# A change to a kernel

A Trainium2 kernel in raw Bass. Each change is traced through the code before it is run; then its result is given, and at the end why.

## The inputs

From the reference program:

~~~python
D_MODEL = 2048
BATCH = 1
SEQ = 256
DEPTH = 1
HEAD_DIM = 128
N_ATT_HEADS = 8
N_KV_GROUPS = 2
HEADS_PER_GROUP = N_ATT_HEADS // N_KV_GROUPS
ATT_WIDTH = N_ATT_HEADS * HEAD_DIM
KV_WIDTH = N_KV_GROUPS * HEAD_DIM
N_CONV_GROUPS = 8
CONV_WIDTH = N_CONV_GROUPS * HEAD_DIM
MIX_WIDTH = ATT_WIDTH + CONV_WIDTH
N_MIX_GROUPS = N_ATT_HEADS + N_CONV_GROUPS
N_BRANCH = 3
CMP_BLOCK = 32
CMP_STRIDE = 16
CMP_HIDDEN = 512
SLC_BLOCK = 64
N_SELECT = 16
WINDOW = 512
Q_BLOCK = 128
CONV_K = 3
PEER_HEADS = 8
N_KEYS = 128
N_EXPERTS = N_KEYS * N_KEYS
PEER_QDIM = 256
PEER_HALF = PEER_QDIM // 2
PEER_TOPK = 16
TOKEN_CHUNK = 128
ALPHA = (2.0 * DEPTH) ** 0.25
BETA = (8.0 * DEPTH) ** -0.25
LN_EPS = 1e-5
RMS_EPS = 1e-6
NEG_INF = -1e30
FORCE_BONUS = 1e4
SPLIT_SIZES = (ATT_WIDTH, KV_WIDTH, KV_WIDTH, KV_WIDTH, KV_WIDTH, KV_WIDTH, KV_WIDTH,
               N_ATT_HEADS * N_BRANCH, CONV_WIDTH, CONV_WIDTH, CONV_WIDTH)
IN_WIDTH = sum(SPLIT_SIZES)
def setup_inputs(seed: int = 0) -> dict:
    key = jax.random.key(seed)
    ks = jax.random.split(key, 24)
    L, D = DEPTH, D_MODEL
    nrm = lambda k, shape, sc: jax.random.normal(k, shape, jnp.float32) * sc
    col_scale = np.concatenate([
        np.ones(ATT_WIDTH), np.ones(KV_WIDTH), np.full(KV_WIDTH, BETA), np.ones(KV_WIDTH),
        np.full(KV_WIDTH, BETA), np.ones(KV_WIDTH), np.full(KV_WIDTH, BETA),
        np.ones(N_ATT_HEADS * N_BRANCH), np.full(CONV_WIDTH, BETA), np.ones(CONV_WIDTH),
        np.ones(CONV_WIDTH)]).astype(np.float32)
    return {
        'x': nrm(ks[0], (BATCH, SEQ, D), 1.0),
        'w_in': nrm(ks[1], (L, D, IN_WIDTH), D ** -0.5) * jnp.asarray(col_scale),
        'cmp_k_pos': nrm(ks[2], (L, CMP_BLOCK, HEAD_DIM), 0.1),
        'cmp_k_w1': nrm(ks[3], (L, CMP_BLOCK * HEAD_DIM, CMP_HIDDEN), (CMP_BLOCK * HEAD_DIM) ** -0.5),
        'cmp_k_b1': nrm(ks[4], (L, CMP_HIDDEN), 0.01),
        'cmp_k_w2': nrm(ks[5], (L, CMP_HIDDEN, HEAD_DIM), CMP_HIDDEN ** -0.5),
        'cmp_v_pos': nrm(ks[6], (L, CMP_BLOCK, HEAD_DIM), 0.1),
        'cmp_v_w1': nrm(ks[7], (L, CMP_BLOCK * HEAD_DIM, CMP_HIDDEN), (CMP_BLOCK * HEAD_DIM) ** -0.5),
        'cmp_v_b1': nrm(ks[8], (L, CMP_HIDDEN), 0.01),
        'cmp_v_w2': nrm(ks[9], (L, CMP_HIDDEN, HEAD_DIM), CMP_HIDDEN ** -0.5),
        'conv_w': nrm(ks[10], (L, CONV_K, CONV_WIDTH), 0.5),
        'head_norm_g': 1.0 + nrm(ks[11], (L, MIX_WIDTH), 0.02),
        'w_out': nrm(ks[12], (L, MIX_WIDTH, D), BETA * MIX_WIDTH ** -0.5),
        'ln1_g': 1.0 + nrm(ks[13], (L, D), 0.02),
        'ln1_b': nrm(ks[14], (L, D), 0.01),
        'w_query': nrm(ks[15], (L, D, PEER_HEADS * PEER_QDIM), D ** -0.5),
        'sub_keys': nrm(ks[16], (L, PEER_HEADS, 2, N_KEYS, PEER_HALF), PEER_HALF ** -0.5),
        'expert_u': nrm(ks[17], (L, N_EXPERTS, D), D ** -0.5),
        'expert_v': nrm(ks[18], (L, N_EXPERTS, D), BETA),
        'ln2_g': 1.0 + nrm(ks[19], (L, D), 0.02),
        'ln2_b': nrm(ks[20], (L, D), 0.01),
    }
def setup_inputs(seed=0):
    import zlib
    import numpy as np
    out = dict(_drawn_inputs(seed))
    spreads = {}
    factors = {'cmp_k_pos': 3.051, 'cmp_k_b1': 31.207, 'cmp_v_b1': 2.96, 'ln2_g': 8.508, 'ln2_b': 16.746}
    for name, (base, spread) in spreads.items():
        noise = np.random.default_rng([zlib.crc32(name.encode()), seed]).standard_normal(out[name].shape)
        drawn = base * np.exp(spread * noise) if base else spread * noise
        out[name] = __import__('jax').numpy.asarray(drawn.astype(out[name].dtype))
    for name, factor in factors.items():
        out[name] = (out[name] * factor).astype(out[name].dtype)
    return out
~~~

## The kernel

This version passes the check below. Parts that the changes do not touch are left out, as marked.

~~~python
import concourse.bass as bass
from concourse import mybir
F32 = mybir.dt.float32
F32R = mybir.dt.float32r
BF16 = mybir.dt.bfloat16
U32 = mybir.dt.uint32
I32 = mybir.dt.int32
ALU = mybir.AluOpType
ACT = mybir.ActivationFunctionType
AX = mybir.AxisListType
P = 128
D = 2048
SEQ = 256
KC = D // P
HD = 128
NH, NG = 8, 2
R = NH // NG
ATT_W = NH * HD
CONV_W = 1024
KV0 = ATT_W
GATE0 = KV0 + 6 * 256
U0 = GATE0 + 3 * NH
B0 = U0 + CONV_W
C0 = B0 + CONV_W
NCMP = (SEQ - 32) // 16 + 1
CHID = 512
NKEY = 128
TOPK = 16
NU = 16
# ... lines 30 to 36 stand in the diff
PE_PICKS = V0_PICKS + TOPK
RD = 8
SPLIT = TOPK * NU - 12
HALF = D // 2
FD = 32
ROWS = (NKEY - FD) * NKEY
SUM0_AT = 8
G_TOK = 8
# ... lines 45 to 57 stand in the diff
TCOL = (slice(0, P), slice(P + 2, SEQ + 2))
JOBS = [(0, (0,)), (1, (0,)), (0, (1,)), (1, (1,))] + [(h, (0, 1)) for h in range(2, PH)]
QBANK = (4, 2)
SBANK = (7, 6)
ALPHA = 2.0 ** 0.25
SCALE = HD ** -0.5
LN_EPS = 1e-5
RMS_EPS = 1e-6
MASKED = 1e30
SLOPES = [2.0 ** (-8.0 * (h + 1) / NH) for h in range(NH)]
RING = 6
TILES = 22
KORD = [[0, 1, 2, 3, 8, 9, 10, 11, 4, 5, 6, 7, 12, 13, 14, 15]] + [list(range(KC))] * 3
def item_table():
    order = [("T", t, c) for t in range(2) for c in range(8)]
    for t in range(2, 10):
        for c in range(8):
            order += [("C", 8 * (t - 2) + c), ("T", t, c)]
    order += [("T", t, c) for t in range(10, TILES) for c in range(8)]
    order += [("O", j, i) for j in range(4) for i in range(KC)]
    return order
ORDER = item_table()
ITEM = {key: n for n, key in enumerate(ORDER)}
N_ITEMS = len(ORDER)
def T(t, c):
    return ITEM["T", t, c]
def C(q):
    return ITEM["C", q]
def O(j, i):
    return ITEM["O", j, i]
def done(t):
    return T(t, 7) + 1
def chunk_end(n):
    return T(n // 2, 4 * (n % 2) + 3) + 1 if n < 2 * TILES else O((n - 2 * TILES) // 4, 4 * (n % 4) + 3) + 1
def chunk_loads(n):
    return n // 4 + (n % 4 >= 2)
def kind_of(t):
    return ("c", "c", "K", "V", "Q", "Q", "C", "U", "B", "C", "U", "B", "K", "V", "Q", "Q", "C", "U", "B", "C", "U", "B")[t]
def evicted(t):
    act_tiles = [i for i in range(TILES) if kind_of(i) in "KVQC"]
    dve_tiles = [i for i in range(TILES) if kind_of(i) in "cUB"]
    return ("acc_act", act_tiles.index(t) + 1) if t in act_tiles else ("acc_dve", dve_tiles.index(t) + 1)
TAP_AT = {7: ((8, 2), (8, 3), (8, 4)), 10: ((12, 0), (12, 2), (12, 3)), 17: ((19, 0), (19, 2), (19, 3)),
          20: ((21, 5), (21, 6), (21, 7))}
def build(nc, x, w_in, cmp_k_pos, cmp_k_w1, cmp_k_b1, cmp_k_w2, cmp_v_pos, cmp_v_w1, cmp_v_b1, cmp_v_w2,
          conv_w, head_norm_g, w_out, ln1_g, ln1_b, w_query, sub_keys, expert_u, expert_v, ln2_g, ln2_b, out):
# ... lines 104 to 120 left out
    K = 1024
# ... lines 122 to 196 left out
    wst = at("wst", [P, FD, 2, P], F32, oc + 96 * K)
    wo_ring = at("wo_ring", [P, 4, 4, 512], F32, o_ring)
    wq_ring = [at(f"wq_ring{i}", [P, 4, 4, 512], F32, (oc + 64 * K, oc + 32 * K)[i]) for i in range(2)]
    scores = at("scores", [P, 2, PH, 2, NKEY], F32, oc + 112 * K)
# ... lines 201 to 209 left out
    rs2 = rtmp("rs2", [P, 2, NKEY])
# ... lines 211 to 219 left out
    gb = rtmp("gb", [2, 2, 2 * NKEY])
    o_lo = top[0]
    w_lo = at("w_lo", [P, RING, 512], F32R)
    eid = at("eid", [P, NU, TOPK], U32, o_lo)
    b_val = at("b_val", [P, NU, TOPK], F32, o_lo + 1 * K)
    b_id = at("b_id", [P, 2, NU, TOPK], F32, o_lo + 2 * K)
    u_dot = at("u_dot", [P, NU, TOPK], F32, o_lo + 4 * K)
    gate = at("gate", [P, NU, TOPK], F32, o_lo + 5 * K)
    n_max = at("n_max", [P, NU], F32, o_lo + 6 * K)
    g_sum = at("g_sum", [P, NU], F32, o_lo + 6 * K + 64)
    g_inv = at("g_inv", [P, NU], F32, o_lo + 6 * K + 128)
# ... lines 231 to 238 left out
    hot1 = at("hot1", [P, 2, G_TOK, FD], F32, o_lo + 9 * K + 512)
    hot2 = at("hot2", [P, 2, G_TOK, NKEY], F32, oc + 56 * K)
# ... lines 241 to 247 left out
    x_slot = [at(f"x_slot{i}", [P, D], F32, o_u + 8 * K * i) for i in range(RX)]
    v_slot = [at(f"v_slot{i}", [P, D], F32, v_home[i]) for i in range(RV)]
    d_slot = x_slot + [u_slot[(TOPK * NU - RU + i) % RU] for i in range(RU)]
# ... lines 251 to 257 left out
    iota_key = at("iota_key", [P, NKEY], F32)
    iota_row = at("iota_row", [P, FD], F32)
# ... lines 260 to 270 left out
    names = """s_ident s_const s_small s_cw2 s_skeys s_lnrow s_ln2row s_out
# ... lines 272 to 276 left out
        row3_ok var_ok std_ok mean_ok st_mm stT_ok yt_mm hT_act hT_dve h1_ok t1_mm s_lnb
        sk_mm sk_ok wq_used q_mm qp_ok gb_mm gb_ok score_mm score_ok
        ids_ok exp_ok dots_done gelu_ok coef_ok diag_ok v_used v_dve eps2_ok var2_ok std2_ok
        h2_mm h2_ok ut_mm ut_ok xs_mm xa_ok weight_ok t0_part part_ok v_scaled v_left pick_mm pick_ok hot_ok key_ok dense_mm dense_ok dense_used t0_sum t1_sum t1_left final_ok""".split()
    S = {n: nc.alloc_semaphore(n) for n in names}
# ... lines 282 to 288 left out
    s_xu = [nc.alloc_semaphore(f"s_xu{i}") for i in range(RX)]
# ... lines 290 to 309 left out
        before = [m for m in range(n) if JOBS[m][0] % 2 == JOBS[n][0] % 2]
# ... lines 311 to 313 left out
    def query_done(n):
        h, ts = JOBS[n]
        if h % 2 and 1 in ts:
            return "wq_used", 2 * h + 2
        return "q_mm", sum(1 for g, us in JOBS[:n + 1] if not (g % 2 and 1 in us))
    block_cm = nc.Block()
    block = block_cm.__enter__()
    @block.sync
    def _(sp):
        def load_x(q):
            sp.dma_start(xh[:, :, 512 * q:512 * q + 512], x_v[:, :, 512 * q:512 * q + 512]).then_inc(s_x[q], 16)
        def load_tile(n):
            t, hh = divmod(n, 2)
            g, kind = (t - 2) // 10, kind_of(t)
            rows = slice(8 * hh, 8 * hh + 8)
            if n >= 4:
                sp.wait_ge(S["lo_done"], chunk_end(n - 4))
            if kind in "KV":
                for b in range(2):
                    sp.dma_start(w_ring[:, n % 4, :, 128 * b:128 * b + 128], kv_v["KV".index(kind), g, b][:, rows, :]
                                 ).then_inc(s_w[n % 4], 16)
                return
            col = KV0 + 256 * t if t < 2 else (0, 0, 0, 256, C0, U0, B0, C0 + 256, U0 + 256, B0 + 256)[(t - 2) % 10] + 512 * g
            for m in range(2):
                sp.dma_start(w_ring[:, n % 4, 4 * m:4 * m + 4, :], win_v[:, 8 * hh + 4 * m:8 * hh + 4 * m + 4, col:col + 256]
                             ).then_inc(s_w[n % 4], 16)
        for n in range(2):
            for m in range(2):
                load_x(2 * n + m)
                sp.dma_start(w_ring[:, n, 4 * m:4 * m + 4, :], win_v[:, 8 * n + 4 * m:8 * n + 4 * m + 4, KV0:KV0 + 256]
                             ).then_inc(s_wh[2 * n + m], 16)
        for n in range(2, 2 * TILES):
            load_tile(n)
        def load_wq(j, q):
            for n in range(2):
                sp.dma_start(wq_ring[j % 2][:, q, 2 * n:2 * n + 2, :],
                             wq_v[:, 4 * q + 2 * n:4 * q + 2 * n + 2, 512 * j:512 * j + 512]
                             ).then_inc((s_wa, s_wb)[j % 2][q], 16)
        for j in range(4):
            for r in range(4):
                sp.wait_ge(S["lo_done"], chunk_end(2 * TILES + 4 * j + r - 4))
                k = KORD[j][4 * r]
                for m in range(2):
                    sp.dma_start(wo_ring[:, r, 2 * m:2 * m + 2, :],
                                 wout_v[:, k + 2 * m:k + 2 * m + 2, 512 * j:512 * j + 512]).then_inc(s_w[r], 16)
                if j == 2:
                    sp.wait_ge(S["sk_mm"], 4)
# ... lines 361 to 385 stand in the diff
            elif f < RD:
                sp.wait_ge(S["dots_done"], TOPK * NU - RD + f + 1)
            else:
                sp.wait_ge(S["dense_used"], f - RD + 1)
            first = ROWS + NKEY * f
            sp.dma_start(d_slot[f % RD][:, :], expert_v[0][first:first + NKEY, :]).then_inc(s_d[f % RD], 16)
        sp.wait_ge(S["dots_done"], TOPK * NU)
        for row, src in ((ln2g_sb, ln2_g), (ln2b_sb, ln2_b)):
            sp.dma_start(row[:, :], src.partition_broadcast(P).rearrange("p a d -> p (a d)")
                         ).then_inc(S["s_ln2row"], 16)
        sp.wait_ge(S["final_ok"], 1)
        last = TOPK * NU - 1
        sp.wait_ge(s_v[last % RV], 16 * (last // RV + 1))
        sp.dma_start(out_v[:, 0, :], y0[:, :]).then_inc(S["s_out"], 16)
        for q in range(4):
            sp.wait_ge(S["final_ok"], q + 2)
            sp.dma_start(out_v[:, 1, 512 * q:512 * q + 512], xh[:, 1, 512 * q:512 * q + 512]).then_inc(S["s_out"], 16)
        sp.wait_ge(S["s_out"], 16 * 5)
    @block.gpsimd
    def _(pool):
        nc.gpsimd.memset(ident[:, :], 0.0)
        pool.drain()
        nc.gpsimd.affine_select(out=ident[:, :], in_=ident[:, :], compare_op=ALU.not_equal, fill=1.0,
                                base=0, pattern=[[-1, P]], channel_multiplier=1).then_inc(S["s_ident"], 1)
        small = [
            (prow[40:72, :], cmp_k_pos[0]),
            (prow[72:104, :], cmp_v_pos[0]),
            (prow[0:24, :], conv_w[0].rearrange("j (b c) -> (j b) c", c=P)),
            (prow[24:40, :], head_norm_g[0].rearrange("(b c) -> b c", c=P)),
            (lnrow[0:16, :], ln1_g[0].rearrange("(b c) -> b c", c=P)),
            (lnrow[16:32, :], ln1_b[0].rearrange("(b c) -> b c", c=P)),
            (b1row[0:1, 0, :], cmp_k_b1),
            (b1row[0:1, 1, :], cmp_v_b1),
        ]
        for dst, src in small:
            pool.dma_start(dst, src).then_inc(S["s_small"], 16)
        nc.gpsimd.memset(blk_hl[:, :, :, 30:32].bitcast(F32), 0.0)
        nc.gpsimd.memset(gw_hl[:, :, 24:32].bitcast(F32), 0.0)
        nc.gpsimd.memset(ones[:, :], 1.0 / HD)
        nc.gpsimd.memset(onerow[:, :], 1.0)
        nc.gpsimd.memset(eps[:, 0:1], RMS_EPS)
        nc.gpsimd.memset(eps[:, 1:2], LN_EPS)
# ... lines 428 to 434 left out
        nc.gpsimd.iota(iota_key[:, :], [[1, NKEY]], base=0, channel_multiplier=0, **kw)
        nc.gpsimd.iota(iota_row[:, :], [[1, FD]], base=NKEY - FD, channel_multiplier=0, **kw)
# ... lines 437 to 462 left out
            load_w1(i)
        for kv in range(2):
            pool.dma_start(w2[:, kv, :, :], (cmp_k_w2, cmp_v_w2)[kv][0].rearrange("(m p) d -> p m d", p=P)
                           ).then_inc(S["s_cw2"], 16)
        for i in range(8, 32):
            load_w1(i)
        pool.wait_ge(S["lo_done"], C(63) + 1)
        pool.dma_start(ln_g[:, :], ln1_g.partition_broadcast(P).rearrange("p a d -> p (a d)")).then_inc(S["s_lnrow"], 16)
        pool.wait_ge(S["slot_used"], done(21))
        pool.dma_start(skeys[:, :, :], sub_keys[0].rearrange("h c n d -> n (h c) d")).then_inc(S["s_skeys"], 16)
        def gather_u(n, k):
            m = TOPK * n + k
            if k == 0:
                pool.wait_ge(S["ids_ok"], n + 2 if n else 1)
            if m == 8:
                pool.wait_ge(S["ids_ok"], 2)
            if 2 <= m <= 5:
                pool.wait_ge(S["t1_mm"], m - 1)
            if m >= RU:
                pool.wait_ge(S["dots_done"], m - RU + 1)
            nc.gpsimd.indirect_dma_start(out=u_slot[m % RU][:, :], out_offset=None, in_=expert_u[0],
                                         in_offset=bass.IndirectOffsetOnAxis(ap=eid[:, n, k:k + 1], axis=0),
                                         bounds_check=ROWS - 1, oob_is_err=False).then_inc(s_u[m % RU], 16)
        def gather_v(n, k):
            m = TOPK * n + k
            if m == 0:
                pool.wait_ge(S["wq_used"], 12)
            if m == EARLY_V:
                pool.wait_ge(S["wq_used"], 16)
            if RV <= m < PE_PICKS + RV:
                pool.wait_ge(S["v_used"], m - RV + 1)
            if m >= PE_PICKS + RV:
                pool.wait_ge(S["v_dve"], m - RV - PE_PICKS + 1)
                if m - RV >= SPLIT:
                    pool.wait_ge(S["v_left"], m - RV - SPLIT + 1)
            src = bass.IndirectOffsetOnAxis(ap=eid[:, n, k:k + 1], axis=0)
            nc.gpsimd.indirect_dma_start(out=v_slot[m % RV][:, :], out_offset=None, in_=expert_v[0], in_offset=src,
                                         bounds_check=ROWS - 1, oob_is_err=False).then_inc(s_v[m % RV], 16)
        for m in range(TOPK * AHEAD):
            gather_u(m // TOPK, m % TOPK)
            if m == TOPK * AHEAD - 9:
                for k in range(EARLY_V):
# ... lines 505 to 511 stand in the diff
                while sent < TOPK * NU:
                    gather_u(sent // TOPK, sent % TOPK)
                    sent += 1
            gather_v(m // TOPK, m % TOPK)
    @block.tensor
    def _(pe):
        def t_slot(t, c):
            n = T(t, c)
            pe.wait_ge(S["lo_done"], n + 1)
            r = n % RING
            for kk in range(2):
                k = 2 * c + kk
                for b in range(2):
                    o = bank[t % 2][:, 256 * b:256 * b + 256]
                    half = slice(128 * b, 128 * b + 128)
                    if kind_of(t) != "V":
                        w = slice(256 * kk + 128 * b, 256 * kk + 128 * b + 128)
                        pairs = ((w_hi[:, r, w], act_hi[:, k, :]), (w_hi[:, r, w], act_lo[:, k, :]),
                                 (w_lo[:, r, w], act_hi[:, k, :]))
                    else:
                        w = slice(256 * kk, 256 * kk + 256)
                        pairs = ((act_hi[:, k, half], w_hi[:, r, w]), (act_hi[:, k, half], w_lo[:, r, w]),
                                 (act_lo[:, k, half], w_hi[:, r, w]))
                    for i, (st, mv) in enumerate(pairs):
                        ins = nc.tensor.matmul(o, st, mv, start=(k == 0 and b == 0 and i == 0),
                                               stop=(k == KC - 1 and i == 2), skip_group_check=True)
            ins.then_inc(S["slot_used"], 1)
        def transpose_unit(u):
            if u % 2 == 0:
                pe.wait_ge(s_x[u // 2], 16)
            if u >= 4:
                pe.wait_ge(S["tr_lo"], u - 3)
            for kk in range(2):
                for t in range(2):
                    col = 128 * (2 * u + kk)
                    ins = nc.tensor.transpose(bank[4 + u % 4][:, 256 * kk + 128 * t:256 * kk + 128 * t + 128],
                                              xh[:, t, col:col + 128], ident[:, :])
            ins.then_inc(S["tr_done"], 1)
        def c_slot(q):
            n = C(q)
            kv, j = divmod(q, 32)
            acc = bank[(2, 4)[kv]]
# ... lines 554 to 655 left out
        def t1_item(i):
            ins = nc.tensor.matmul(bank[1][:, :], mixr[:, i, :], wo_ring[:, i // 4, i % 4, :], start=(i == 0),
                                   stop=(i == KC - 1))
            if i % 4 == 3:
                ins.then_inc(S["t1_mm"], 1)
# ... lines 661 to 665 left out
        def query_mm(n, c, k):
# ... lines 667 to 674 left out
            if h % 2 and 1 in ts:
                if c and k % 4 == 3:
                    ins.then_inc(S["wq_used"], 1)
# ... lines 678 to 839 left out
        def pick_transposes(t):
            pe.wait_ge(S["weight_ok"], PH * (t + 1))
            units = slice(PH * t, PH * t + PH)
# ... lines 843 to 845 left out
        def dense_rows(t, b):
            g = NG_T * t + b
# ... lines 848 to 851 left out
                pe.wait_ge(S["dense_ok"], g - 1)
            for i in range(G_TOK):
                ins = nc.tensor.matmul(bank[4 * t + g % 2][:, FD * i:FD * i + FD], hot2[:, g % 2, i, :], hot1[:, g % 2, i, :],
                                       start=True, stop=True, skip_group_check=True)
            ins.then_inc(S["dense_mm"], 1)
        def dense_mm(t, f):
            for q in range(4):
                ins = nc.tensor.matmul(bank[(4 if t == 0 else 0) + q][:, :], wst[:, f, t, :], d_slot[f % RD][:, 512 * q:512 * q + 512],
                                       start=(f == 0), stop=(f == FD - 1 and (t == 0 or q >= 2)))
                if f == FD - 1 and (t == 0 or q >= 2):
                    ins.then_inc(S[("t0_sum", "t1_sum")[t]], 1)
            if t and f < FD - RD:
                ins.then_inc(S["dense_used"], 1)
        def sums_back(t):
            src = (sum0, sum1)[t]
            for c in range(KC):
                nc.tensor.matmul(bank[(4, 0)[t] + c // 4][:, P * (c % 4):P * (c % 4) + P], src[:, c, :], ident[:, :],
                                 is_transpose=True, start=False, stop=False, skip_group_check=True)
        def h_transposes(i):
            t, c0 = divmod(4 * i, KC)
            if i >= 2:
                pe.wait_ge(S["h2_ok"], i - 1)
            for c in range(4):
                ins = nc.tensor.transpose(bank[i % 2][:, P * c:P * c + P], xh[:, t, P * (c0 + c):P * (c0 + c) + P], ident[:, :])
            ins.then_inc(S["h2_mm"], 1)
        def u_transposes(j):
            i, g = divmod(j, 4)
            if g == 0:
                pe.wait_ge(s_xu[i % RX], 16 * (i // RX + 1))
            if j >= 2:
                pe.wait_ge(S["ut_ok"], j - 1)
            for c in range(4):
                ins = nc.tensor.transpose(bank[j % 2][:, P * c:P * c + P],
                                          x_slot[i % RX][:, 512 * g + P * c:512 * g + P * c + P], ident[:, :])
            ins.then_inc(S["ut_mm"], 1)
        def u_dots(j):
            i, g = divmod(j, 4)
            pe.wait_ge(S["ut_ok"], j + 1)
            if g == 0 and i:
                pe.wait_ge(S["xa_ok"], i)
            for c in range(4):
                ins = nc.tensor.matmul(bank[2][:, 0:SEQ], uT[:, j % 2, c, :], hT2[:, 4 * g + c, :],
# ... lines 894 to 914 stand in the diff
                dense_rows(0, m - BUILD0_AT)
            if m == V0_PICKS:
                for c in range(KC):
                    ins = nc.tensor.matmul(bank[4 + c // 4][:, P * (c % 4):P * (c % 4) + P], xh[:, 0, P * c:P * c + P],
                                           ident_a[:, :], start=False, stop=True, skip_group_check=True)
                ins.then_inc(S["t0_part"], 1)
                pe.wait_ge(S["dense_ok"], NG_T)
            if m == V0_PICKS + 2:
                pe.wait_ge(S["part_ok"], 1)
                pick_transposes(1)
            if m >= BUILD1_AT:
                dense_rows(1, m - BUILD1_AT)
            pe.wait_ge(S["v_scaled"], m + 1)
            for c in range(KC):
                ins = nc.tensor.matmul(bank[(4 if n < PH else 0) + c // 4][:, P * (c % 4):P * (c % 4) + P],
# ... lines 930 to 935 stand in the diff
        pe.wait_ge(S["part_ok"], 2)
        for f in range(FD):
            if f == SUM0_AT:
                sums_back(0)
                sums_back(1)
            pe.wait_ge(s_d[f % RD], 16 * (f // RD + 1))
            dense_mm(0, f)
            dense_mm(1, f)
        pe.wait_ge(S["diag_ok"], 1)
        for m in range(SPLIT, TOPK * NU):
            if m == SPLIT + 6:
                pe.wait_ge(S["v_dve"], SPLIT - PE_PICKS)
                for q in range(2):
                    nc.tensor.matmul(bank[q][:, :], ident[:, :], xh[:, 1, 512 * q:512 * q + 512], start=False, stop=False)
            pe.wait_ge(s_v[m % RV], 16 * (m // RV + 1))
            for q in range(2):
                ins = nc.tensor.matmul(bank[q][:, :], diag[:, m % TOPK, :], v_slot[m % RV][:, 512 * q:512 * q + 512],
                                       start=False, stop=(m == TOPK * NU - 1))
                if m == TOPK * NU - 1:
                    ins.then_inc(S["t1_left"], 1)
            if m < TOPK * NU - 1:
                ins.then_inc(S["v_left"], 1)
    @block.scalar
    def _(act):
        at_item = [0]
        def hi_to(end):
            while at_item[0] < end:
                n = at_item[0]
                key = ORDER[n]
                if key[0] == "C":
                    if key[1] % 2 == 0:
                        act.wait_ge(s_w1[key[1] // 2 % 5], 16 * (key[1] // 10 + 1))
                elif key[0] == "T" and n < 8:
                    if n % 2 == 0:
                        act.wait_ge(s_wh[n // 2], 16)
                elif key[2] % 4 == 0:
                    m = 2 * key[1] + key[2] // 4 if key[0] == "T" else 2 * TILES + 4 * key[1] + key[2] // 4
                    act.wait_ge(s_w[m % 4], 32 * chunk_loads(m))
                if n >= RING:
                    act.wait_ge(S["slot_used"], n - RING + 1)
                nc.scalar.activation(w_hi[:, n % RING, :], raw_item(n), ACT.Copy).then_inc(S["hi_done"], 1)
                at_item[0] += 1
# ... lines 978 to 1184 left out
        def score_out(n):
# ... lines 1186 to 1188 left out
                act.wait_ge(S["h1_ok"], 1)
            nc.scalar.activation(scores[:, ts[0]:ts[-1] + 1, h, :, :],
                                 bview(SBANK[h % 2], 2, 2, NKEY)[:, ts[0]:ts[-1] + 1, :, :], ACT.Copy
                                 ).then_inc(S["score_ok"], 1)
        row_out(0, 12, 14, 3, 4)
        root_of(0)
        query_out(0)
        stats_out(0, 6)
        gb_out(0)
        score_out(0)
        def expo_gate(n):
            act.wait_ge(S["ids_ok"], n + 2)
            nc.scalar.activation(b_val[:, n, :], b_val[:, n, :], ACT.Exp, bias=n_max[:, n:n + 1],
                                 scale=lnrs[:, n // PH:n // PH + 1], accum_out=g_sum[:, n:n + 1]).then_inc(S["exp_ok"], 1)
        def gelu_unit(n):
            act.wait_ge(S["dots_done"], TOPK * (n + 1))
            nc.scalar.activation(u_dot[:, n, :], u_dot[:, n, :], ACT.Gelu_apprx_tanh).then_inc(S["gelu_ok"], 1)
        def scaled(m):
            n, k = divmod(m, TOPK)
            if k == 0:
                act.wait_ge(S["coef_ok"], n + 1)
            act.wait_ge(s_v[m % RV], 16 * (m // RV + 1))
            nc.scalar.activation(v_slot[m % RV][:, :], v_slot[m % RV][:, :], ACT.Copy, scale=gate[:, n, k:k + 1]
                                 ).then_inc(S["v_scaled"], 1)
        def sums_out(t):
            act.wait_ge(*((S["t0_part"], 1), (S["v_used"], PE_PICKS))[t])
            for q in range(4):
                ins = nc.scalar.activation((sum0, sum1)[t][:, 4 * q:4 * q + 4, :].rearrange("p c t -> p (c t)"),
                                           bank[(4, 0)[t] + q][:, :], ACT.Copy)
            ins.then_inc(S["part_ok"], 1)
        def root(t):
            act.wait_ge(S["var2_ok"], t + 1)
            nc.scalar.activation(l2rs[:, t:t + 1], l2mv[:, t, 1:2], ACT.Sqrt, bias=eps2[:, 0:1]
                                 ).then_inc(S["std2_ok"], 1)
        query_out(1)
        gb_out(1)
        score_out(1)
        for j in range(4):
            row_out(1, 4 * j, 4 * j + 4, j % 2, 6 + j)
        root_of(1)
        stats_out(1, 0)
        for n in range(2, len(JOBS)):
            query_out(n)
# ... lines 1232 to 1240 stand in the diff
                nc.scalar.activation(pickT[:, 0, 1, :], bank[6][:, P:2 * P], ACT.Copy, scale=-1.0)
            nc.scalar.activation(pickT[:, t, :, :].rearrange("p a t -> p (a t)"), bank[(3, 6)[t]][:, 0:3 * P], ACT.Copy
                                 ).then_inc(S["pick_ok"], 1)
        def key_rows(b):
            g = NG_T + b
            act.wait_ge(S["dense_mm"], g - 1)
            for i in range(G_TOK):
                nc.scalar.activation(hot2[:, g % 2, i, :], iota_key[:, :], ACT.Abs,
                                     bias=pickT[:, 0, 1, G_TOK * b + i:G_TOK * b + i + 1])
            act.drain()
            nc.scalar.activation(hot2[:, g % 2, :, :], hot2[:, g % 2, :, :], ACT.Relu, bias=iota_key[:, 1:2], scale=-1.0
                                 ).then_inc(S["key_ok"], 1)
        def h_out(i):
            t, c0 = divmod(4 * i, KC)
            act.wait_ge(S["h2_mm"], i + 1)
            nc.scalar.activation(hT2[:, c0:c0 + 4, P * t:P * t + P], bview(i % 2, 4, P), ACT.Copy).then_inc(S["h2_ok"], 1)
        def u_out(j):
            act.wait_ge(S["ut_mm"], j + 1)
            nc.scalar.activation(uT[:, j % 2, :, :], bview(j % 2, 4, P), ACT.Copy).then_inc(S["ut_ok"], 1)
        def u_gelu(i):
            act.wait_ge(S["xs_mm"], i + 1)
            if i in XIDS:
                act.wait_ge(S["ids_ok"], XIDS[i])
            nc.scalar.activation(wst[:, XORD[i], :, :].rearrange("p a t -> p (a t)"), bank[2][:, 0:SEQ], ACT.Gelu_apprx_tanh
                                 ).then_inc(S["xa_ok"], 1)
# ... lines 1266 to 1294 stand in the diff
                picks_out(1)
            if m >= BUILD1_AT and (m - BUILD1_AT) % 2 == 0:
                if m == BUILD1_AT:
                    act.drain()
                key_rows(m - BUILD1_AT + 1)
        for b in range(PE_PICKS - BUILD1_AT, NG_T):
            if b % 2 == 0:
                key_rows(b + 1)
        sums_out(1)
        for n in (14, 15):
            gelu_unit(n)
        act.wait_ge(S["coef_ok"], NU)
        act.wait_ge(S["dense_used"], SUM0_AT + 1)
        for k in range(SPLIT % TOPK, TOPK):
            ins = nc.scalar.activation(diag[:, k, :], ident[:, :], ACT.Copy, scale=gate[:, NU - 1, k:k + 1])
        ins.then_inc(S["diag_ok"], 1)
        for t in range(2):
            root(t)
    @block.vector
    def _(dve):
        V = nc.vector
        at_item = [0]
        def lo_to(end):
            while at_item[0] < end:
                n = at_item[0]
                dve.wait_ge(S["hi_done"], n + 1)
                V.tensor_tensor(w_lo[:, n % RING, :], raw_item(n), w_hi[:, n % RING, :].bitcast(F32), ALU.subtract
                                ).then_inc(S["lo_done"], 1)
                at_item[0] += 1
        def transpose_lo(u):
            dve.wait_ge(S["tr_hi"], u + 1)
            V.tensor_tensor(act_lo[:, 2 * u:2 * u + 2, :], bview(4 + u % 4, 2, SEQ),
                            act_hi[:, 2 * u:2 * u + 2, :].bitcast(F32), ALU.subtract).then_inc(S["tr_lo"], 1)
        def blocks(kv):
            dve.wait_ge(S["slot_used"], done(kv))
            for g in range(NG):
                for hh in range(2):
                    src = bank[kv][:, 256 * g + 16 * hh:256 * g + 16 * hh + 240].rearrange("p (n s) -> p s n", s=16)
                    add = params[:, 40 + 32 * kv + 16 * hh:56 + 32 * kv + 16 * hh].unsqueeze(2).to_broadcast([P, 16, NCMP])
                    V.tensor_tensor(blk[:, 16 * hh:16 * hh + 16, 15 * g:15 * g + 15], src, add, ALU.add)
            dve.drain().then_inc(S["blk_raw"], 1)
            dve.drain().then_inc(S["acc_dve"], 1)
        def blocks_lo(kv):
# ... lines 1338 to 1439 left out
        for t in range(2, TILES):
            for c in range(8):
                lo_to(T(t, c))
                first = 2 if t < 10 else 5
                if t > 2 and c == first and kind_of(t - 1) == "U":
# ... lines 1445 to 1449 left out
                if t > 2 and c == first and kind_of(t - 1) == "B":
# ... lines 1451 to 1570 left out
        def first_ids():
# ... lines 1572 to 1605 left out
            V.scalar_tensor_tensor(eid[:, 0, 0:8], b_id[:, 0, 0, 0:8], float(NKEY), b_id[:, 1, 0, 0:8], ALU.mult, ALU.add
                                   ).then_inc(S["ids_ok"], 1)
        def ids(n):
            t, h = divmod(n, PH)
            if 1 <= n < PH:
# ... lines 1611 to 1656 left out
            V.scalar_tensor_tensor(eid[:, n, new], b_id[:, 0, n, new], float(NKEY), b_id[:, 1, n, new], ALU.mult, ALU.add
                                   ).then_inc(S["ids_ok"], 1)
        def dot(n, k):
            m = TOPK * n + k
            dve.wait_ge(s_u[m % RU], 16 * (m // RU + 1))
            V.scalar_tensor_tensor(u_slot[m % RU][:, :], u_slot[m % RU][:, :], 1.0, xh[:, n // PH, :], ALU.mult, ALU.mult,
# ... lines 1663 to 1668 left out
        def gates_of(n):
            dve.wait_ge(S["gelu_ok"], n + 1)
            dve.drain()
            V.tensor_scalar(kept[:, :], b_id[:, 0, n, :], float(NKEY - FD), -1.0, ALU.is_lt, ALU.mult)
# ... lines 1673 to 1676 left out
        def hot_rows(t, b):
            g = NG_T * t + b
# ... lines 1679 to 1684 left out
            V.tensor_tensor(hot1[:, g % 2, :, :], iota_row[:, :].unsqueeze(1).to_broadcast([P, G_TOK, FD]),
                            row.to_broadcast([P, G_TOK, FD]), ALU.is_equal)
            if t == 0 or b % 2 == 0:
                V.tensor_tensor(hot2[:, g % 2, :, :], iota_key[:, :].unsqueeze(1).to_broadcast([P, G_TOK, NKEY]),
                                key.to_broadcast([P, G_TOK, NKEY]), ALU.is_equal)
            dve.drain()
            V.tensor_tensor(hot1[:, g % 2, :, :], hot1[:, g % 2, :, :], coef.to_broadcast([P, G_TOK, FD]), ALU.mult
# ... lines 1692 to 1694 left out
        def weigh(t, b):
            g = NG_T * t + b
            if b == 0:
                dve.wait_ge(S["xa_ok"], FD)
            dve.wait_ge(S["dense_mm"], g + 1)
            cols = wst[:, :, t, G_TOK * b:G_TOK * b + G_TOK]
            V.tensor_tensor(cols, bview(4 * t + g % 2, G_TOK, FD).rearrange("p t f -> p f t"), cols, ALU.mult
                            ).then_inc(S["dense_ok"], 1)
        def add_row(m):
            n, k = divmod(m, TOPK)
            dve.wait_ge(s_v[m % RV], 16 * (m // RV + 1))
            V.scalar_tensor_tensor(xh[:, 1, :], v_slot[m % RV][:, :], gate[:, n, k:k + 1], xh[:, 1, :], ALU.mult, ALU.add)
            dve.drain().then_inc(S["v_dve"], 1)
        def add_right(m):
            n, k = divmod(m, TOPK)
            dve.wait_ge(s_v[m % RV], 16 * (m // RV + 1))
            V.scalar_tensor_tensor(xh[:, 1, HALF:D], v_slot[m % RV][:, HALF:D], gate[:, n, k:k + 1], xh[:, 1, HALF:D],
                                   ALU.mult, ALU.add)
            dve.drain().then_inc(S["v_dve"], 1)
        def stats_of(t):
            dve.drain()
            V.bn_aggr(l2mv[:, t, :], l2st[:, t, :, :])
            dve.drain().then_inc(S["var2_ok"], 1)
        def root_inverse(t):
            dve.wait_ge(S["std2_ok"], t + 1)
            V.reciprocal(l2rs[:, t:t + 1], l2rs[:, t:t + 1])
            dve.drain()
        V.memset(eps2[:, :], LN_EPS).then_inc(S["eps2_ok"], 1)
        first_ids()
        dve.wait_ge(S["s_lnb"], 16)
        token_major(0, 1)
        ids(0)
        for n in range(NU):
            for k in range(TOPK):
                dot(n, k)
                if n == NU - 1:
                    dve.drain()
                if (n, k) == (0, 1):
                    dve.wait_ge(S["t1_mm"], 4)
                    last_row(1)
                    mean_of(1)
                if (n, k) in IDS_AT:
                    ids(IDS_AT[n, k])
                if (n, k) == (0, 8):
                    inverse_std(1)
                    dve.wait_ge(S["yt_mm"], 9)
# ... lines 1741 to 1752 stand in the diff
                    hot_rows(0, HOT0_AT[m])
                if m in WEIGH0_AT:
                    weigh(0, WEIGH0_AT[m])
                if m in HOT1_AT:
                    hot_rows(1, HOT1_AT[m])
        for b in range(len(HOT1_AT), NG_T):
            hot_rows(1, b)
        for b in (NG_T - 2, NG_T - 1):
            weigh(1, b)
        V.tensor_scalar(xh[:, 1, :], xh[:, 1, :], ALPHA, None, ALU.mult)
        dve.drain()
        for m in range(PE_PICKS, TOPK * NU):
            if m == PE_PICKS + TOPK:
                for u in (NU - 2, NU - 1):
                    gates_of(u)
            if m == TOPK * NU - 10:
                for q in range(4):
                    dve.wait_ge(S["t0_sum"], q + 1)
                    V.bn_stats(l2st[:, 0, q, :], bank[4 + q][:, :])
                stats_of(0)
            if m == TOPK * NU - 8:
                dve.wait_ge(S["s_ln2row"], 32)
                root_inverse(0)
                V.scalar_tensor_tensor(y0[:, :], psum_all[:, 4:8, :].rearrange("p a b -> p (a b)"), l2mv[:, 0, 0:1],
                                       ln2g_sb[:, :], ALU.subtract, ALU.mult)
                dve.drain()
                V.scalar_tensor_tensor(y0[:, :], y0[:, :], l2rs[:, 0:1], ln2b_sb[:, :], ALU.mult, ALU.add
                                       ).then_inc(S["final_ok"], 1)
            if m == TOPK * NU - 3:
                dve.wait_ge(S["t1_sum"], 2)
                V.tensor_tensor(xh[:, 1, HALF:D], xh[:, 1, HALF:D], psum_all[:, 2:4, :].rearrange("p a b -> p (a b)"), ALU.add)
                dve.drain()
            if m < SPLIT:
                add_row(m)
            else:
                add_right(m)
        for q in (2, 3, 0, 1):
            if q < 2:
                dve.wait_ge(S["t1_left"], q + 1)
            V.bn_stats(l2st[:, 1, q, :], xh[:, 1, 512 * q:512 * q + 512] if q >= 2 else bank[q][:, :])
        stats_of(1)
        root_inverse(1)
        for q in range(4):
# ... lines 1796 to 1802 left out
_INS = ['x', 'w_in', 'cmp_k_pos', 'cmp_k_w1', 'cmp_k_b1', 'cmp_k_w2', 'cmp_v_pos', 'cmp_v_w1', 'cmp_v_b1',
        'cmp_v_w2', 'conv_w', 'head_norm_g', 'w_out', 'ln1_g', 'ln1_b', 'w_query', 'sub_keys', 'expert_u',
# ... lines 1805 to 1820 left out
~~~

## The check

Each version is built for the chip and then run in the instruction-level simulator with its race detector on. The run must end, and the outputs must be finite and agree with the reference within bounds. A version can fail by a data race, a semaphore race, a deadlock, NaN or inf, wrong values, a read of memory that it has not written, or a refusal by the build. The simulator fills memory that was never written with NaN and refuses most reads of bytes that still belong to an earlier tile. The race detector takes semaphore waits and drains, with what follows from them, as order. Queue order serves between TensorE's matmuls and transposes, except in the row-tile case below; on another engine it does not order a compute instruction's write after an earlier compute instruction's read, whatever the distance. It also counts as data races, when nothing orders them, two engines on one PSUM bank and 32-partition quadrant, reads included; two matmuls from different row tiles of one tiling mode into one bank and quadrant; and two Pool instructions in which different Q7 cores both read or both write the same 16 partitions, the cores being counted from each operand's start partition. A wait on an engine's compute instruction covers its earlier compute instructions. Most reads of SBUF or PSUM bytes last written under another tensor's name are refused, padding included.

## Change 1, to the kernel above

~~~diff
--- before.py
+++ after.py
@@ -30,7 +30,7 @@
 RU = 6
 RX = 2
 RV = 6
-AHEAD = 4
+AHEAD = 3
 EARLY_V = 4
 PH = 8
 V0_PICKS = TOPK * PH
@@ -45,13 +45,14 @@
 NG_T = P // G_TOK
 XORD = [*range(8), *range(16, 32), *range(8, 16)]
 XIDS = {8: PH + 1, 24: NU + 1, **{16 + i: PH + 2 + i for i in range(PH)}}
-X_FIRST = 16
-BUILD0_AT = V0_PICKS - NG_T
+X_FIRST = 20
+BUILD0_AT = V0_PICKS - NG_T - 2
 PICKS0_AT = BUILD0_AT - 8
 BUILD1_AT = V0_PICKS + 5
-IDS_AT = {(0, 4): 1, **{divmod(17 + 19 * (n - 2) // 2, TOPK): n for n in range(2, NU)}}
-UNIT_AT = {(64 * (n - 3) + 4) // 5 + 4: n for n in range(4, 13)}
-HOT0_AT = {198 + 5 * b // 4: b for b in range(NG_T)}
+IDS_AT = {(0, 4): 1, **{divmod(17 + 9 * (n - 2) if n < PH else 74 + 19 * (n - PH) // 2, TOPK): n for n in range(2, NU)}}
+UNIT_AT = {80 * n // 7 - 13: n for n in range(2, 14)}
+EXPO1_AT = 76
+HOT0_AT = {199 + 13 * b // 10: b for b in range(NG_T)}
 WEIGH0_AT = {max(HOT0_AT) + 2 + i: NG_T - 2 + i for i in range(2)}
 HOT1_AT = {14 * TOPK + 5 + 3 * b // 2: b for b in range(NG_T)}
 HTW = SEQ + 2
@@ -361,25 +362,27 @@
                     sp.wait_ge(S["y_conv"], 4)
                     sp.wait_ge(S["norm_mm"], 8)
                     load_wq(0, r)
+        def load_x_block(i):
+            first = ROWS + NKEY * XORD[i]
+            sp.dma_start(x_slot[i % RX][:, :], expert_u[0][first:first + NKEY, :]).then_inc(s_xu[i % RX], 16)
         sp.wait_ge(S["slot_used"], O(3, 7) + 1)
         load_wq(1, 0)
         load_wq(1, 2)
         sp.wait_ge(S["slot_used"], N_ITEMS)
         sp.dma_start(ln_b[:, :], ln1_b.partition_broadcast(P).rearrange("p a d -> p (a d)")).then_inc(S["s_lnb"], 16)
         load_wq(1, 1)
+        sp.wait_ge(S["t1_mm"], 4)
+        for i in range(RX):
+            load_x_block(i)
         sp.wait_ge(S["h1_ok"], 1)
         load_wq(1, 3)
         for j in range(2, 4):
             for q in range(4):
                 sp.wait_ge(S["wq_used"], 4 * (j - 2) + q + 1)
                 load_wq(j, q)
-        sp.wait_ge(S["wq_used"], 12)
-        sp.wait_ge(S["t1_mm"], 4)
-        for i in range(FD):
-            if i >= RX:
-                sp.wait_ge(S["ut_mm"], 4 * (i - RX + 1))
-            first = ROWS + NKEY * XORD[i]
-            sp.dma_start(x_slot[i % RX][:, :], expert_u[0][first:first + NKEY, :]).then_inc(s_xu[i % RX], 16)
+        for i in range(RX, FD):
+            sp.wait_ge(S["ut_mm"], 4 * (i - RX + 1))
+            load_x_block(i)
         for f in range(FD):
             if f < RX:
                 sp.wait_ge(S["ut_mm"], 4 * (FD - RX + f + 1))
@@ -505,7 +508,7 @@
                     gather_v(0, k)
         sent = TOPK * AHEAD
         for m in range(EARLY_V, TOPK * NU):
-            while sent < min(TOPK * NU, TOPK * AHEAD + (m + 1) * 5 // 4):
+            while sent < min(TOPK * NU, TOPK * AHEAD + (m + 1) * 7 // 5):
                 gather_u(sent // TOPK, sent % TOPK)
                 sent += 1
             if m == PE_PICKS:
@@ -894,21 +897,20 @@
                                        start=(g == 0 and c == 0), stop=(g == 3 and c == 3))
             if g == 3:
                 ins.then_inc(S["xs_mm"], 1)
-        def u_step(j):
-            if j < 4 * FD:
-                u_transposes(j)
-            if 0 < j <= 4 * FD:
-                u_dots(j - 1)
         pe.wait_ge(S["h1_ok"], 1)
         pe.wait_ge(S["score_ok"], len(JOBS))
         for i in range(2 * KC // 4):
             h_transposes(i)
         pe.wait_ge(S["h2_ok"], 2 * KC // 4)
         for j in range(X_FIRST):
-            u_step(j)
+            u_transposes(j)
+            if j:
+                u_dots(j - 1)
         for m in range(PE_PICKS):
             n, k = divmod(m, TOPK)
-            u_step(X_FIRST + m)
+            j = X_FIRST + m
+            if j < 4 * FD:
+                u_transposes(j)
             if m == PICKS0_AT:
                 pick_transposes(0)
             if BUILD0_AT <= m < V0_PICKS:
@@ -930,6 +932,8 @@
                                        v_slot[m % RV][:, P * c:P * c + P], ident[:, :], is_transpose=True,
                                        start=(m in (0, V0_PICKS) and c % 4 == 0), stop=False, skip_group_check=True)
             ins.then_inc(S["v_used"], 1)
+            if j <= 4 * FD:
+                u_dots(j - 1)
         for b in range(TOPK - 5, NG_T):
             dense_rows(1, b)
         pe.wait_ge(S["dense_ok"], 2 * NG_T)
@@ -1232,9 +1236,9 @@
             if 0 in JOBS[n][1]:
                 gb_out(n)
             score_out(n)
-            if n in (5, 7, 8):
-                expo_gate((5, 7, 8).index(n))
-                gelu_unit((5, 7, 8).index(n))
+            if n == 5:
+                expo_gate(0)
+                gelu_unit(0)
         def picks_out(t):
             act.wait_ge(S["pick_mm"], t + 1)
             if t:
@@ -1266,29 +1270,28 @@
         def u_step(j):
             if j < 4 * FD:
                 u_out(j)
-            if j and j % 4 == 0 and j <= 4 * FD:
+            if j > 4 and j % 4 == 1 and j <= 4 * FD + 1:
                 u_gelu(j // 4 - 1)
         def unit(n):
-            expo_gate(n)
+            if n < PH:
+                expo_gate(n)
             gelu_unit(n)
         act.wait_ge(S["eps2_ok"], 1)
         for i in range(2 * KC // 4):
             h_out(i)
+        unit(1)
         for j in range(X_FIRST):
             u_step(j)
-        unit(3)
         for m in range(PE_PICKS):
             if m in UNIT_AT:
                 unit(UNIT_AT[m])
-                if UNIT_AT[m] == 12:
-                    for n in range(13, NU):
-                        expo_gate(n)
-            if m == V0_PICKS + 4:
-                gelu_unit(13)
+            if m == EXPO1_AT:
+                for n in range(PH, NU):
+                    expo_gate(n)
+            scaled(m)
             u_step(X_FIRST + m)
             if m == PICKS0_AT:
                 picks_out(0)
-            scaled(m)
             if m == V0_PICKS - 1:
                 sums_out(0)
             if m == V0_PICKS + 2:
@@ -1741,12 +1744,12 @@
                     for half in range(2):
                         token_major(1, half)
                     dve.drain().then_inc(S["h1_ok"], 1)
-                if n and n <= 12 and k == 10:
+                if 1 <= n <= PH and k == 12:
                     weights_of(n - 1)
-                if (n, k) == (13, 4):
-                    for u in range(12, NU):
+                if (n, k) == (9, 12):
+                    for u in range(PH, NU):
                         weights_of(u)
-                if n and n < NU - 1 and k == 10:
+                if 1 <= n < NU - 1 and k == 14:
                     gates_of(n - 1)
                 m = TOPK * n + k
                 if m in HOT0_AT:
~~~

### Trace

**Step 1. Hunks in order.**
- Constants: `AHEAD` 4→3, `X_FIRST` 16→20, `BUILD0_AT` from `V0_PICKS - NG_T` to that minus 2, with `PICKS0_AT` following. `IDS_AT`, `UNIT_AT` and `HOT0_AT` are re-spaced; `EXPO1_AT` is new.
- Sync: the first two `x_slot` loads (`s_xu`) move ahead of the `h1_ok` wait; the `wq_used` 12 wait goes.
- Pool: gather pacing 5/4→7/5.
- Tensor: `u_step` is split; `u_dots(j - 1)` now follows the pick transposes (banks 0, 1, 2; `ut_mm`, `xs_mm`).
- Scalar: only unit 0 stays in the query loop. `u_gelu` shifts to `j % 4 == 1`, and `scaled(m)` runs before `u_step`.
- Vector: `weights_of` and `gates_of` move to k = 12 and 14.

**Step 2. Split u pipeline on TensorE.** Does `u_out(j)` overwrite `uT[:, j % 2]` before `u_dots(j-2)` has read it? The pre-loop runs transposes 0..19 and dots 0..18. At m=0, j=20: transposes 20, then dots 19. `u_out(20)` waits `ut_mm` 21, and `u_dots(18)` precedes transposes 20 on TensorE, whose matmuls complete in program order. Bank reuse is held by `pe.wait_ge(S["ut_ok"], j - 1)`. Last trip: j=128, m=108, no transposes, dots 127. All 128 dots are issued once.

**Step 3. `u_gelu` against `xa_ok`.** On ScalarE, j=5 runs `u_gelu(0)` and needs `xs_mm` 1 from dots 3, issued just after transposes 4. On TensorE, dots 4 follow transposes 5 and wait `xa_ok` 1. ScalarE reaches that gelu after `u_out(5)`, needing only transposes 5. Middle trip j=21, m=1: `scaled(1)`, `u_out(21)`, `u_gelu(4)`; its dots 19 belong to m=0. Last: j=129, m=109, `u_gelu(31)`, dots 127 issued at m=108. No cycle here, and `xa_ok` 32 is reached.

**Step 4. Pacing and units.** Can ScalarE wait on dots whose gathers sit behind its own picks? `UNIT_AT` gives unit 2 at m=9, which needs 48 dots; 48 u gathers are sent before gather_v 4. Unit 8 at m=78 needs 144. With `v_used` 78, Pool has passed gather_v 83, so sent is 48+84·7//5 = 165. Unit 12 at m=124 needs 208; Pool at 129 has sent 48+182 = 230. `EXPO1_AT` 76 needs `ids_ok` 17, from `ids(15)` at dot 140; sent there is at least 48+114 = 162. Enough throughout.

**Step 5. Vector moves.** `gates_of(0)` at dot 30 needs `gelu_ok` 1, which comes in the query loop. `gates_of(1)` at dot 46 needs `unit(1)`, placed before the u pre-loop and needing 32 dots. `weights_of(2)` at dot 60 needs `unit(2)` at m=9, whose earlier picks need only coefficient 0 from dot 30. The bulk `weights_of(8..15)` at dot 156 needs the exps of m=76. Consistent.

**Step 6. Early `x_slot` loads.** The first two loads drop `wq_used` 12 but keep `t1_mm` 4. `x_slot` lies at `o_u`; what shared those bytes is in lines left out. Whether another reader overlaps cannot be settled from the printed code. It stays open as a possible race.

**Step 7. Dense builds for t=0.** `NG_T` is 128 // 8 = 16. `BUILD0_AT` was 112 and is now 128 − 16 − 2 = 110. The TensorE guard is unchanged: `if BUILD0_AT <= m < V0_PICKS:` then `dense_rows(0, m - BUILD0_AT)`. Before, m = 112..127 gave b = 0..15. Now m = 110..127 gives b = 0..17. First trip b=0 into bank 0 at m=110 is fine: `u_dots(127)` at m=108 had waited `ut_ok` 128. At m=125, b=15 is the last real group. At m=126, b=16 and m=127, b=17 remain, and no printed line stops them.

**Step 8. What `dense_rows(0, 16)` needs.** There g = 16. It reads `hot2[:, 0]` and `hot1[:, 0]` and writes bank 0, after `pe.wait_ge(S["dense_ok"], g - 1)`, which is 15. `weigh(0, 14)` sits at dot 220 and can run, since `dense_mm` 15 was reached at m=124. The lines with the `hot_ok` wait are left out; a group-g read of `hot1` can be ordered only on group g's writer. For g=16 that writer is `hot_rows(1, 0)`, at `HOT1_AT` dot 14·16+5 = 229.

**Step 9. Can dot 229 and `hot_rows(1, 0)` be reached with TensorE stopped at m=126?** `v_used` stands at 126, so Pool gets past gather_v 131, sends u up to 48+133·7//5 = 234 and stops at gather_v 132. Dot 229 is therefore reachable. The t=1 picks live in `pickT`, written by `picks_out(1)` on ScalarE at m=130 after `pick_mm` 2. TensorE issues that in `pick_transposes(1)` at m = `V0_PICKS + 2` = 130. TensorE at 126 thus waits for Vector, which waits for `pick_ok` 2, which needs TensorE at 130. The `pick_ok` wait in `hot_rows` is in lines left out, but `key_rows` shows the t=1 tokens taken from `pickT`.

**Step 10. The second extra call.** Group 17 at m=127 has an odd b in the t=1 numbering, so its `hot2` is made by `key_rows(1)` on ScalarE, at m=133 after `scaled(133)`. That needs gather_v 133, held by `v_used` 128, which TensorE reaches only after m=127. A wait for those keys would close a second cycle. If both extra calls somehow passed, `dense_mm` would stand at 18 before any t=1 build. `weigh(1, 0)`, waiting for 17, could then read bank 4 before its results are put there. No variant gives a right result.

**Step 11. Weighing.** The two surplus `dense_rows` calls occur on every schedule, and the dependency through `pick_transposes(1)` points forward on the same TensorE queue. The open `x_slot` question is only possible. Should the left-out waits be weaker than reasoned, the surplus would show as a race on `hot1` or as wrong sums. The forecast is a hang at m=126 of the pick loop.

Verdict before the run: it deadlocks (chance of passing: 4 in 100).

### Result

The version deadlocked.

~~~text
DeadlockException: Deadlock detected!
simulate(): machine quiescent with 9 timeline(s) still parked — deadlock:
  Core 0: ACT waits for PE, PE waits for DVE, DVE waits for ACT.
  Core 0: ACT is stuck at I-12866 (Activation, kernel.py:1220): t0_part (Sem193) is 0 and must be >= 1. PE I-10376 (Matmult, kernel.py:920) would add 1, but comes 65 instructions after I-10308, where PE is stuck.
  Core 0: PE is stuck at I-10308 (EventSemaphore, just before kernel.py:857): hot_ok (Sem199) is 16 and must be >= 17. DVE I-15419 (TensorTensor, kernel.py:1694) would add 1, but comes 4 instructions after I-15415, where DVE is stuck; 15 more instructions would add to it.
  Core 0: DVE is stuck at I-15415 (EventSemaphore, just before kernel.py:1688): pick_ok (Sem198) is 1 and must be >= 2. ACT I-12879 (Activation, kernel.py:1246) would add 1, but comes 9 instructions after I-12866, where ACT is stuck.
  Core 0: SP is stuck at I-482 (DMACopy, kernel.py:394): dots_done (Sem177) is 230 and must be >= 251. DVE I-15421 (TensorScalarPtr, kernel.py:1665) would add 1, but comes 5 instructions after I-15415, where DVE is stuck; 25 more instructions would add to it.
  Core 0: PL is stuck at I-2152 (RegisterMove, just before kernel.py:502): v_used (Sem181) is 126 and must be >= 127. PE I-10333 (Matmult, kernel.py:931) would add 1, but comes 24
~~~

## Trying a fix

Steps 7 to 9 found this. PE, before line 857, wants hot_ok 17 for surplus group 16; DVE wants pick_ok 2; ACT wants t0_part 1, which PE adds later. The build range must end after NG_T groups, keeping BUILD0_AT's earlier start.

~~~diff
--- before.py
+++ after.py
@@ -914,5 +914,5 @@
             if m == PICKS0_AT:
                 pick_transposes(0)
-            if BUILD0_AT <= m < V0_PICKS:
+            if BUILD0_AT <= m < BUILD0_AT + NG_T:
                 dense_rows(0, m - BUILD0_AT)
             if m == V0_PICKS:
~~~

The range becomes m = 110..125, so b runs 0..15 and PE reaches t0_part at m = 128. There dense_ok 16 comes from weigh(0, 15) at dot 221; with v_used 128, Pool can have sent 48 + 134*7//5 = 235 u gathers. Left-out lines may still hide a race, likely around the early x_slot loads or moved weights; the counts otherwise favour passing. Chance of passing: 85 in 100.

The patched version passed the check.

The run confirms that ending the window after `NG_T` groups lets the program finish, though the patched version was not run on a chip. The patch cures the fault: it removes the surplus calls, adds no wait and keeps the earlier `BUILD0_AT`. It gives up no part of the change. The early `x_slot` loads and the moved weights, named in the forecast as likely risks from left-out lines, brought no failure in this run.

## Why change 1 failed

The kernel's own count decides: one `dense_rows(0, b)` call for each of the `NG_T` groups of t = 0. Before the change, `BUILD0_AT` was `V0_PICKS - NG_T`, so the bound `m < V0_PICKS` closed the window after exactly 16 calls. A chip would be harmed too (not run): the Trainium skill's page on debugging hangs lists an unsatisfiable set of semaphore waits as a cause of a hang.

The trace in hindsight. The forecast of a hang at m = 126 was right. Step 7 decided it by counting calls against groups, and steps 8 and 9 followed the surplus group to the stop. Steps 8 to 10 rested on left-out waits for `hot_ok`, `pick_ok` and the keys; the message prints the first two. Step 9 closed the ring through `pick_transposes(1)` at m = 130; ScalarE actually parks earlier, in `sums_out(0)`, on `t0_part`, a further forward need on the same TensorE queue. The second extra call of step 10 was not reached; the repair removes it too. The doubt of step 6 about `x_slot` is settled for the simulator by the patched version, which keeps those loads.

To carry over. When a change moves the start of a loop window, recount the calls that the window makes against the number of groups, and look for an end bound still tied to the old start.
